# A change to a kernel

A Trainium2 kernel in raw Bass. Each change is traced through the code before it is run; then its result is given, and at the end why.

## The inputs

From the reference program:

~~~python
D_MODEL = 1024
BATCH = 1
SEQ = 1024
DEPTH = 1
MIX_WIDTH = D_MODEL
CONV_WIDTH = MIX_WIDTH // 2
CONV_GROUPS = 8
CONV_K = 3
RET_WIDTH = MIX_WIDTH - CONV_WIDTH
RET_HEADS = 4
RET_HEAD_DIM = RET_WIDTH // RET_HEADS
RET_CHUNK = 128
ROPE_BASE = 10000.0
D_FF = 4 * D_MODEL
NORM_EPS = 1e-6
IN_COLS = 3 * CONV_WIDTH + 4 * RET_WIDTH
DEPTH_2 = 2
N_MIXERS = 2
CONV_K_2 = 4
EPS = 1e-6
M_INNER = 2 * D_MODEL
M_HEADS = 4
M_DV = M_INNER // M_HEADS
M_DK = M_DV // 2
M_CHUNK = 64
R_WIDTH = 3 * D_MODEL // 2
R_BLOCKS = 8
R_BS = R_WIDTH // R_BLOCKS
LRU_C = 8.0
N_A = (DEPTH_2 + 1) // 2
N_B = DEPTH_2 // 2
_drawn_inputs = setup_inputs
def setup_inputs(seed=0):
    out = dict(first_inputs(seed))
    for name, value in second_inputs(seed + 1).items():
        if name != "x":
            out[name + "_2"] = value
    return out
def setup_inputs(seed=0):
    import zlib
    import numpy as np
    out = dict(_drawn_inputs(seed))
    spreads = {}
    factors = {'m_b_i_2': 64.0,
     'm_skip_2': 3.599,
     'r_b_a_2': 39.77,
     'r_b_x_2': 23.819,
     'm_norm_w_2': 3.074}
    for name, (base, spread) in spreads.items():
        noise = np.random.default_rng([zlib.crc32(name.encode()), seed]).standard_normal(out[name].shape)
        drawn = base * np.exp(spread * noise) if base else spread * noise
        out[name] = __import__('jax').numpy.asarray(drawn.astype(out[name].dtype))
    for name, factor in factors.items():
        out[name] = (out[name] * factor).astype(out[name].dtype)
    return out
~~~

## The kernel

This version passes the check below. Parts that the changes do not touch are left out, as marked.

~~~python
from contextlib import ExitStack
import concourse.bass as bass
from concourse import mybir
F32 = mybir.dt.float32
F32R = mybir.dt.float32r
ACT = mybir.ActivationFunctionType
ALU = mybir.AluOpType
ds = bass.ds
P = 128
D = 1024
S = 1024
KT = D // P
HALF = 512
EPS = 1e-6
# ... lines 15 to 21 stand in the diff
M_HEADS = 4
M_INNER = 2048
MT = M_INNER // P
# ... lines 25 to 28 left out
ROWS = M_HEADS * NCH
R_WIDTH = 1536
R_TILES = R_WIDTH // P
# ... lines 32 to 54 left out
    at, out = 0, {}
# ... lines 56 to 59 left out
UNIT0, UNITS = first_of(2)
PROJ0, _ = first_of(3)
AUX0, _ = first_of(4)
UNITS_OF = {row[0]: row[2] for row in PHASES}
PROJ_OF = {row[0]: row[3] for row in PHASES}
# ... lines 65 to 71 stand in the diff
       ("lam", R_TILES)]
VEC_AT = {}
# ... lines 74 to 85 left out
def from1(n):
    return n + 1
def from16(n):
    return n + 16
def build(nc, d):
    ctx = ExitStack()
    with ctx:
# ... lines 93 to 95 left out
        def sem(name):
            by_name[name] = ctx.enter_context(nc.semaphore(name))
            return by_name[name]
# ... lines 99 to 114 left out
        def place(name, shape, dt=F32, at=None):
            size = 4
            for n in shape[1:]:
                size *= n
            size = (size + 31) // 32 * 32
            where = top[0] if at is None else at
            t = nc.alloc_sbuf_tensor_at(name, list(shape), dt, offset=where)
            assert where + size <= end, (name, where + size - end)
            if at is None:
                top[0] += size
            return t, where + size
        def keep(name, shape, dt=F32):
# ... lines 127 to 133 left out
        ident = keep("ident", [P, P])
        identr = keep("identr", [P, P], F32R)
        ones = keep("ones", [P, P])
        eps = keep("eps", [P, 1])
        zero = keep("zero", [P, 1])
        onesr = keep("onesr", [P, 4], F32R)
# ... lines 140 to 144 left out
        def v(name, k=0, n=1):
            return vec[:, ds(VEC_AT[name] + k, n)]
        Ap = keep("tile_a", [P, 8 + S])
        A = Ap[:, 8:8 + S]
        B = keep("tile_b", [P, S])
        C = keep("tile_c", [P, S])
        Dt = keep("tile_d", [P, S])
        U_AT = top[0]
        Uh = keep("u_hi", [P, KT, S], F32R)
        Ul = keep("u_lo", [P, KT, S], F32R)
        V_AT = top[0]
# ... lines 156 to 158 left out
        def area(at, limit):
            cur = [at]
            def put(name, shape, dt=F32):
                t, cur[0] = place(name, shape, dt, at=cur[0])
# ... lines 163 to 168 stand in the diff
        QXh, QXl = put("qx_hi", [P, S], F32R), put("qx_lo", [P, S], F32R)
        Kth, Ktl = put("kt_hi", [P, S], F32R), put("kt_lo", [P, S], F32R)
# ... lines 171 to 178 left out
        Cp = put("conv_in", [P, 8 + S])
        put = area(V_AT, end)
        E = put("inner_e", [P, S])
# ... lines 182 to 202 left out
        cols = put("cols", [P, 5, ROWS])
        hc = put("head_cols", [P, 6, NCH])
        dlb = put("dlb", [P, ROWS])
        num = put("m_num", [P, DV])
        dcol = put("m_dcol", [P, 8])
# ... lines 208 to 241 left out
        Z3 = place("lru_z", [P, RT, S], F32, at=V_AT)[0]
        I3 = place("lru_i", [P, RT, S], F32, at=V_AT + 4 * RT * S)[0]
        PJ = ctx.enter_context(nc.psum_tensor("proj", [P, 2, 1024], F32))
# ... lines 245 to 250 stand in the diff
        w_used = [sem("w_used0"), sem("w_used1")]
        pj_full = [sem("pj_full0"), sem("pj_full1")]
# ... lines 253 to 262 stand in the diff
        rstd_ready = sem("rstd_ready")
        y_ready = sem("y_ready")
        u_rounded = sem("u_rounded")
# ... lines 266 to 268 left out
        x_scaled = sem("x_scaled")
        def use(phase, i, k):
            return slot_uses(UNIT0[phase], UNITS_OF[phase], i, k)
        def tile(phase, i, k):
            return slot_uses(PROJ0[phase], PROJ_OF[phase], i, k)
# ... lines 274 to 280 stand in the diff
        PE_SUMS = {p: (1, 3, 5, 7) if p in ("norm1", "norm4") else (7,) for p in NORMS}
        def sums_before(phase, t, by_pe):
            n = 0
            for p in NORMS:
                for u in range(1, 7):
                    if p == phase and u >= t:
                        return n
                    n += (u in PE_SUMS[p]) == by_pe
                if p == phase:
                    return n
        GREADY = dict(ret=1, conv=5, ffn=9, lru=41)
        block = ctx.enter_context(nc.Block())
        w_in = d["w_in"].rearrange("(t p) n -> p t n", p=P)
        w_out = d["w_out"].rearrange("(t p) n -> p t n", p=P)
        w_up = d["w_up"].rearrange("(t p) n -> p t n", p=P)
# ... lines 296 to 302 left out
        r_out = d["r_w_out"].rearrange("(t p) n -> p t n", p=P)
        def sems(names):
# ... lines 305 to 328 stand in the diff
                dst = raw[:, k % 2, :].rearrange("p (t n) -> p t n", n=width)[:, 0:src.shape[1], 0:src.shape[2]]
                sp.dma_start(dst, src).then_inc(w_loaded[k % 2], 16)
# ... lines 331 to 375 left out
            def head(i, last):
# ... lines 377 to 389 left out
                for k in range(2, 4):
                    load("mlstm", i, 4 + k, m_out[:, ds(i * VT, VT), k * 256:(k + 1) * 256], 256)
# ... lines 392 to 400 stand in the diff
            with sp.Fori(0, R_PAIRS) as i:
# ... lines 402 to 405 left out
                    load("lru", i, k, w[ds(i, 1), :, :].rearrange("a p (t n) -> (a p) t n", n=P), P)
# ... lines 407 to 417 stand in the diff
            pool.wait_ge(consts_r, 4)
            def split_unit(s, n):
                pool.wait_ge(w_loaded[s], 16 * n + 16)
                pool.wait_ge(w_used[s], n + 1)
                nc.gpsimd.tensor_tensor(wh[:, s, :], raw[:, s, :], zero[:, 0:1].broadcast_to([P, 1024]),
                                        ALU.add).then_inc(w_rounded, 1)
# ... lines 424 to 430 stand in the diff
                        pool.wait_ge(sq_ready, first + t + 1)
                        nc.gpsimd.tensor_tensor(C[:, :], C[:, :], (A, B)[t % 2][:, :], ALU.add) \
# ... lines 433 to 439 stand in the diff
                        nc.gpsimd.tensor_tensor(Ul[:, t, :], (A, B, C)[t % 3][:, :], Uh[:, t, :].bitcast(F32),
                                                ALU.subtract).then_inc(u_ready[1], 1)
            def split_units(first, after):
                with pool.Fori(0, (after - first) // 2 - 1) as i:
                    split_unit(1, i + first // 2)
                    split_unit(0, i + (first // 2 + 1))
                split_unit(1, after // 2 - 1)
            norm("norm1", 0)
            split_units(0, UNIT0["norm2"])
# ... lines 449 to 456 stand in the diff
                for hf in range(2):
                    tok = slice(hf * HALF, (hf + 1) * HALF)
                    pool.wait_ge(h["h_kt0hi"], 2 * i + (hf + 1))
# ... lines 460 to 490 left out
                    nc.gpsimd.tensor_tensor(I3[:, t, :], I3[:, t, :], A[:, :], ALU.mult).then_inc(l["l_ix"], 1)
# ... lines 492 to 506 left out
        def _(pe):
# ... lines 508 to 519 left out
            def start_aux(phase, i, k):
                pe.wait_ge(ax_free[k % 2], aux(phase, i, k))
# ... lines 522 to 540 left out
            def down(phase, i, k0, p0, gh, gl, kts, ready=None, closes_first=True):
                s = k0 % 2
                start_unit(phase, i, k0)
                for kt in range(kts):
                    if ready is not None:
                        pe.wait_ge(g_ready, ready + kt + 1)
                    for j in range(2):
                        if kt == 0:
                            start_tile(phase, i, p0 + j)
                        for h2 in range(2):
                            tok = slice(h2 * HALF, (h2 + 1) * HALF)
# ... lines 552 to 559 left out
            def down_rest(phase, i, k0, p0, gh, gl, kts):
                for k in range(1, 4):
# ... lines 562 to 568 stand in the diff
                own = PE_SUMS[phase]
                for t in own[:-1] + ("C",) + own[-1:]:
                    if t == "C":
                        pe.wait_ge(sq_added, sums_before(phase, 8, False))
                    else:
                        pe.wait_ge(sq_ready, first + t + 1)
# ... lines 575 to 594 stand in the diff
                up("ret", i, 1, 1)
                up("ret", i, 2, 2)
# ... lines 597 to 603 left out
                pe.wait_ge(pj_free[0], tile("ret", i, 2) + 1)
# ... lines 605 to 651 left out
            norm_sums("norm2")
            with pe.Fori(0, FF_BLOCKS) as i:
# ... lines 654 to 660 stand in the diff
            for k in range(2):
                start_unit("gate", 0, k)
                for q in range(4):
                    kt = 4 * k + q
                    pe.wait_ge(*u_wait("norm4")(kt))
                    for j in range(2):
# ... lines 667 to 673 stand in the diff
                for k in range(6):
                    up("inner", i, k, k)
# ... lines 676 to 687 left out
                    start_tile("mlstm", i, p)
# ... lines 689 to 721 left out
                    pe.wait_ge(pj_free[kk], tile("mlstm", i, 6 + kk) + 1)
# ... lines 723 to 739 left out
                    pe.wait_ge(pj_free[s], tile("mlstm", i, 6 + s) + 1)
# ... lines 741 to 809 left out
            with pe.Fori(0, R_PAIRS) as i:
# ... lines 811 to 814 left out
                for k in range(2):
                    s = k
                    start_unit("lru", i, 4 + k)
                    for t in range(RT):
# ... lines 819 to 821 left out
                        for q in qs:
                            for j in range(2):
                                tok = slice(j * HALF, (j + 1) * HALF)
# ... lines 825 to 828 left out
                        ins.then_inc(pj_full[p % 2], 1)
# ... lines 830 to 843 stand in the diff
            def fn(out, in_, func, scale=1.0, bias=0.0):
                return nc.scalar.activation(out, in_, func, bias=bias, scale=scale)
            def norm(phase):
                first = 8 * NORMS.index(phase)
                for t in range(KT):
                    if phase == "norm4":
                        act.wait_ge(x_scaled, t + 1)
                    elif phase == "norm1":
                        for s in range(2):
                            act.wait_ge(pj_free[s], tile("read", 0, 6) + 1)
                    else:
                        ph, i, p = SOURCE[phase]
                        act.wait_ge(pj_free[t % 2], tile(ph, i, p + t) + 1)
                    if t >= 3:
# ... lines 858 to 881 stand in the diff
                act.wait_ge(s, 4)
            with act.Fori(0, RET_HEADS) as i:
                for q in range(2):
                    act.wait_ge(pj_full[q], tile("ret", i, q) + 1)
# ... lines 886 to 896 left out
                act.wait_ge(pj_full[0], tile("ret", i, 2) + 1)
# ... lines 898 to 910 left out
                fn(A[:, :], AX[:, 0, :], ACT.Square).then_inc(ax_free[0], 1)
                act.wait_ge(pj_full[1], tile("ret", i, 3) + 1)
# ... lines 913 to 921 stand in the diff
                for cc in range(2):
                    p = 3 * cc
                    act.wait_ge(pj_full[p % 2], tile("conv", i, p) + 1)
                    act.wait_ge(c["c_n"], from1(2 * i + cc))
                    fn(B[:, :], PJ[:, p % 2, :], ACT.Copy).then_inc(pj_free[p % 2], 1)
                    p = 3 * cc + 2
# ... lines 928 to 936 stand in the diff
                        .then_inc(g_rounded, 1)
            norm("norm2")
# ... lines 939 to 954 left out
                act.wait_ge(pj_full[k], tile("gate", 0, k) + 1)
                fn(GR[:, k * HALF:(k + 1) * HALF], PJ[0:2 * M_HEADS, k, 0:HALF], ACT.Identity, 1.0, mbif[:, :]).then_inc(pj_free[k], 1)
            for k in range(2):
                act.wait_ge(pj_free[k], tile("gate", 0, k) + 1)
# ... lines 959 to 984 left out
            with act.Fori(0, MT // 2) as i:
                for jj in range(2):
# ... lines 987 to 989 left out
                    act.wait_ge(pj_full[s], tile("inner", i, p) + 1)
# ... lines 991 to 993 left out
                    act.wait_ge(pj_free[s], tile("inner", i, p) + 1)
# ... lines 995 to 1004 left out
                    act.wait_ge(pj_full[s], tile("inner", i, p + 1) + 1)
# ... lines 1006 to 1008 left out
                    act.wait_ge(pj_full[s], tile("inner", i, p + 2) + 1)
                    act.wait_ge(m["st_o"], from16(32 * i + 16 * jj))
                    fn(O[:, :], PJ[:, s, :], ACT.Sigmoid).then_inc(pj_free[s], 1)
                    act.wait_ge(pj_free[s], tile("inner", i, p + 2) + 1)
                    act.dma_start(o_kept[ds(j, 1), :, :].rearrange("a p s -> (a p) s"), O[:, :]) \
                        .then_inc(m["st_o"], 16)
                    act.wait_ge(m["m_zs"], from1(2 * i + (jj + 1)))
                    act.dma_start(zs_kept[ds(j, 1), :, :].rearrange("a p s -> (a p) s"), Q[:, :]) \
                        .then_inc(m["st_zs"], 16)
# ... lines 1018 to 1027 stand in the diff
            def head(i, last):
                act.wait_ge(pj_full[1], tile("mlstm", i, 0))
# ... lines 1030 to 1032 left out
                    act.wait_ge(pj_full[p % 2], tile("mlstm", i, p) + 1)
# ... lines 1034 to 1038 left out
                    act.wait_ge(pj_full[kk], tile("mlstm", i, 4 + kk) + 1)
# ... lines 1040 to 1043 left out
                    act.wait_ge(pj_full[kk], tile("mlstm", i, 6 + kk) + 1)
# ... lines 1045 to 1059 left out
                for step in range(NCH + 2):
# ... lines 1061 to 1075 left out
                    if step >= 2:
                        n = step - 2
                        act.wait_ge(h["h_y"], from1(NCH * i + (n + 1)))
                        fn(GXh[:, :, n * P:(n + 1) * P], yy[:, :].rearrange("p (t s) -> p t s", t=VT),
                           ACT.Copy).then_inc(h["h_yhi"], 1)
                if not last:
                    for u in range(4):
# ... lines 1083 to 1088 stand in the diff
            norm("norm5")
            with act.Fori(0, R_PAIRS) as i:
# ... lines 1091 to 1139 left out
        def _(dve):
            raise_starts(dve, "dve")
            V = nc.vector
            def tt(out, a, b, op=ALU.mult):
                return V.tensor_tensor(out, a, b, op)
            def stt(out, a, s, b, op0=ALU.mult, op1=ALU.add):
                return V.scalar_tensor_tensor(out=out, in0=a, scalar=s, in1=b, op0=op0, op1=op1)
# ... lines 1147 to 1152 stand in the diff
                    for t in range(KT):
                        stt(X[:, t, :], X[:, t, :], v(g, t), Dt[:, :], ALU.mult, ALU.mult).then_inc(x_scaled, 1)
                    return
                for t in range(KT):
                    if t >= 3:
                        dve.wait_ge(u_ready[(t - 3) % 2], UREADY[phase] // 2 + (t - 3) // 2 + 1)
                    stt((A, B, C)[t % 3][:, :], X[:, t, :], v(g, t), Dt[:, :], ALU.mult, ALU.mult) \
                        .then_inc(y_ready, 1)
                    if t % 2 == 1:
                        u = t - 1
                        dve.wait_ge(u_rounded, UREADY[phase] + u + 1)
                        lo(Ul[:, u, :], (A, B, C)[u % 3][:, :], Uh[:, u, :]).then_inc(u_ready[0], 1)
            def add_down_tile(phase, i, p0, t):
                s = (p0 + t) % 2
                dve.wait_ge(pj_full[s], tile(phase, i, p0 + t) + 1)
                tt(X[:, t, :], PJ[:, s, :], X[:, t, :], ALU.add).then_inc(pj_free[s], 1)
            def add_down(phase, i, p0):
                for t in range(KT):
# ... lines 1171 to 1183 stand in the diff
            with dve.Fori(0, RET_HEADS) as i:
                for q in range(2):
                    scale = 1.0 if q == 0 else float(P) ** -0.5
                    dve.wait_ge(pj_full[q], tile("ret", i, q) + 1)
# ... lines 1188 to 1190 left out
                    dve.wait_ge(pj_free[q], tile("ret", i, q) + 1)
# ... lines 1192 to 1216 left out
                for n in range(NCH - 1):
# ... lines 1218 to 1221 left out
                        ins.then_inc(r["r_state"], 1)
                    else:
# ... lines 1224 to 1229 stand in the diff
                dve.wait_ge(pj_free[1], tile("ret", i, 3) + 1)
                tt(C[:, :], C[:, :], Dt[:, :]).then_inc(r["r_y"], 1)
                dve.wait_ge(g_rounded, i + (GREADY["ret"] + 1))
# ... lines 1233 to 1240 left out
            with dve.Fori(0, 2) as i:
                for cc in range(2):
                    q = 2 * i + cc
                    p = 3 * cc + 1
                    dve.wait_ge(pj_full[p % 2], tile("conv", i, p) + 1)
# ... lines 1246 to 1260 stand in the diff
                    dve.wait_ge(g_rounded, 2 * i + (GREADY["conv"] + cc + 1))
                    tt(Gl[:, ds(q, 1), :].rearrange("p a s -> p (a s)"), Dt[:, :],
# ... lines 1263 to 1266 left out
            with dve.Fori(0, FF_BLOCKS) as i:
                for k in range(5):
                    if k < 4:
                        T = (A, B)[k % 2]
# ... lines 1271 to 1325 left out
            with dve.Fori(0, MT // 2) as i:
                for jj in range(2):
                    j = 2 * i + jj
                    p = 3 * jj
# ... lines 1330 to 1341 stand in the diff
                    dve.wait_ge(m["st_zs"], from16(32 * i + 16 * jj))
# ... lines 1343 to 1350 stand in the diff
                    .then_inc(h["h_xsplit"], 1)
            def head(i, last):
# ... lines 1353 to 1392 left out
                for step in range(NCH + 2):
# ... lines 1394 to 1402 left out
                    if 1 <= step <= NCH:
                        n = step - 1
                        g = NCH * i + n
                        dve.wait_ge(h["h_qc"], from1(g + 1))
                        V.tensor_scalar(dcol[:, 0:1], AX[:, 1, 0:1], hc[:, 2, n:n + 1], AX[:, 1, 2:3], ALU.mult,
# ... lines 1408 to 1424 stand in the diff
                        dve.wait_ge(h["h_hh"], from1(g + 1))
                        V.bn_stats(bst[:, 0:6], hh[:, :]).then_inc(h["h_st"], 1)
                        dve.wait_ge(h["h_st"], g + 1)
# ... lines 1428 to 1440 left out
                    if 1 <= step <= NCH:
# ... lines 1442 to 1445 left out
                        V.tensor_scalar(hh[:, :], hh[:, :], mst[:, 0:1], mst[:, 3:4], ALU.subtract, ALU.mult) \
                            .then_inc(h["h_hn"], 1)
                for t in range(KT):
# ... lines 1449 to 1456 stand in the diff
            norm("norm5")
            V.memset(Ap[:, 0:8], 0.0).then_inc(l["l_pad"], 1)
            dve.wait_ge(l["l_pad"], 1)
            with dve.Fori(0, R_PAIRS) as i:
                for t in range(RT):
                    j = 3 * i + t
# ... lines 1463 to 1474 stand in the diff
                def minus_rest(t):
                    dve.wait_ge(l["l_aa"], 3 * i + (t + 1))
                    stt(R3[:, t, :], R3[:, t, :], 1.0, Dt[:, :], ALU.add, ALU.mult).then_inc(l["l_e"], 1)
# ... lines 1478 to 1481 left out
                for t in range(RT):
# ... lines 1483 to 1493 left out
                    tt(B[:, :], Z3[:, t, :], R3[:, t, :]).then_inc(l["l_y"], 1)
                    if t < RT - 1:
# ... lines 1496 to 1508 stand in the diff
    from concourse.bass_utils import run_bass_kernel_spmd
    arrays = {k: np.asarray(v) for k, v in inputs.items()}
# ... lines 1511 to 1534 left out
    const = {
# ... lines 1536 to 1541 left out
        "xi": np.broadcast_to(xi[None], (P, RET_HEADS, P)),
        "negmask": np.where(diff >= 0, 0.0, -1e30),
# ... lines 1544 to 1550 stand in the diff
        "rba": arrays["r_b_a_2"][0], "rbx": arrays["r_b_x_2"][0], "lam": arrays["r_lam_2"][0],
    }
    packed = {k: columns(a) for k, a in vectors.items()}
    packed["zeta"] = zeta.T
# ... lines 1555 to 1561 stand in the diff
        "r_w_in": arrays["r_w_in_2"][0], "r_w_out": arrays["r_w_out_2"][0],
        "gate_a": gate_weight(arrays["r_w_a_2"][0]), "gate_x": gate_weight(arrays["r_w_x_2"][0]),
# ... lines 1564 to 1574 left out
~~~

## The check

Each version is built for the chip and then run in the instruction-level simulator with its race detector on. The run must end, and the outputs must be finite and agree with the reference within bounds. A version can fail by a data race, a semaphore race, a deadlock, NaN or inf, wrong values, a read of memory that it has not written, or a refusal by the build. The simulator fills memory that was never written with NaN and refuses most reads of bytes that still belong to an earlier tile.

## Change 1, to the kernel above

~~~diff
--- before.py
+++ after.py
@@ -15,7 +15,7 @@
 RET_HEADS = 4
 CONV_TILES = 4
 CHUNK = 128
-CONSTS = 9 * 16
+CONSTS = 8 * 16
 NCH = S // CHUNK
 RET_COL = 1536
 FF_BLOCKS = 8
@@ -65,7 +65,7 @@
 AUX_OF = {row[0]: row[4] for row in PHASES}
 def slot_uses(first, per, i, k):
     return first // 2 + (per // 2) * i + k // 2
-VEC = [("n1g", KT), ("n2g", KT), ("n3g", KT), ("n4g", KT), ("n5g", KT), ("n6g", KT),
+VEC = [("n1g", KT), ("n2g", KT), ("n3g", KT), ("n4g", KT), ("n5g", KT),
        ("cnw", 3 * CONV_TILES), ("cng", CONV_TILES), ("rng", RET_HEADS), ("zeta", RET_HEADS),
        ("chunk_decay", RET_HEADS), ("mcw", 4 * MT), ("mcb", MT), ("mnw", MT), ("msk", MT),
        ("rcw", 4 * R_TILES), ("rcb", R_TILES), ("rba", R_TILES), ("rbx", R_TILES),
@@ -163,6 +163,9 @@
                 assert cur[0] <= limit, (name, cur[0] - limit)
                 return t
             return put
+        XT = place("tokens", [P, S // P, D], F32, at=U_AT)[0]
+        gain6 = place("gain6", [P, D], F32, at=V_AT)[0]
+        rcol = place("rstd6", [P, 2, 2 * (S // P)], F32, at=V_AT + 4 * D)[0]
         put = area(X_AT, X_END)
         Qh, Ql = put("q_hi", [P, S], F32R), put("q_lo", [P, S], F32R)
         Kh, Kl = put("k_hi", [P, S], F32R), put("k_lo", [P, S], F32R)
@@ -245,6 +248,7 @@
         AX = ctx.enter_context(nc.psum_tensor("aux", [P, 2, 1024], F32))
         consts = sem("consts")
         consts_r = sem("consts_r")
+        ident_loaded = sem("ident_loaded")
         w_loaded = [sem("w_loaded0"), sem("w_loaded1")]
         w_rounded = sem("w_rounded")
         w_split = [sem("w_split0"), sem("w_split1")]
@@ -253,10 +257,13 @@
         pj_free = [sem("pj_free0"), sem("pj_free1")]
         ax_full = [sem("ax_full0"), sem("ax_full1")]
         ax_free = [sem("ax_free0"), sem("ax_free1")]
-        xt_loaded = [sem("xt_loaded0"), sem("xt_loaded1")]
+        xt_loaded = [sem("xt_loaded%d" % t) for t in range(4)]
         x_spilled = sem("x_spilled")
         x_back = [sem("x_back0"), sem("x_back1"), sem("x_back2")]
-        out_stored = [sem("out_stored0"), sem("out_stored1")]
+        out_stored = sem("out_stored")
+        gain6_loaded = sem("gain6_loaded")
+        r6_root = sem("r6_root")
+        r6_ready = sem("r6_ready")
         sq_ready = sem("sq_ready")
         sq_used = sem("sq_used")
         sq_added = sem("sq_added")
@@ -274,7 +281,7 @@
         def aux(phase, i, k):
             return slot_uses(AUX0[phase], AUX_OF[phase], i, k)
         NORMS = ["norm1", "norm2", "norm3", "norm4", "norm5", "norm6"]
-        GAINS = dict(norm1="n1g", norm2="n2g", norm3="n3g", norm4="n4g", norm5="n5g", norm6="n6g")
+        GAINS = dict(norm1="n1g", norm2="n2g", norm3="n3g", norm4="n4g", norm5="n5g")
         SOURCE = dict(norm1=("read", 0, 0), norm2=("conv_down", 0, 0), norm3=("ffn", FF_BLOCKS - 1, 4),
                       norm5=("mlstm", M_HEADS - 1, 8), norm6=("lru", R_PAIRS - 1, 12))
         UREADY = dict(norm1=0, norm2=8, norm4=16, norm5=24)
@@ -305,24 +312,23 @@
             return {n: sem(n) for n in names.split()}
         r = sems("r_swapped r_sin r_rotated r_qhi r_qlo r_qx r_qxhi r_qxlo r_khi r_klo "
                  "r_kthi r_vthi r_smhi r_smlo r_state r_shi r_slo r_rstd r_y1 r_y")
-        c = sems("c_pad c_0 c_1 c_2 c_sq c_rstd c_n")
+        c = sems("c_pad c_taps c_sq c_rstd c_n")
         f_sq = sem("f_sq")
-        m = sems("m_pad m_c0 m_c1 m_c2 m_conv m_xc m_zn m_zs st_xm st_xc st_zn st_zs st_o "
+        m = sems("m_pad m_taps m_conv m_xc m_zn m_zs st_xm st_xc st_zn st_zs st_o "
                  "g_stored g_back ga_exp ga_abs ga_step ga_last ga_lastback ga_m ga_mback ga_rows ga_exps "
                  "ga_dl lam_abs lam_exp")
         h = sems("h_x0 h_x1 h_xround h_xsplit h_vhi h_qhi h_khi h_hc h_diag h_w "
                  "h_smhi h_smlo h_c h_chi h_clo0 h_clo1 h_den h_och h_znc h_zsc "
-                 "h_s0 h_sw h_kt0hi h_kt1hi h_kt0lo h_kt1lo h_qc h_sv h_cu h_t1 h_num h_d0 h_d1 h_d2 h_oT h_hh h_st h_st2 h_std h_rs h_hn h_hnT "
+                 "h_s0 h_sw h_kt0hi h_kt1hi h_kt0lo h_kt1lo h_qc h_sv h_cu h_t1 h_num h_dsteps h_oT h_hh h_st h_st2 h_std h_rs h_hn h_hnT "
                  "h_y1 h_y h_yhi h_done")
-        l = sems("l_pad l_c0 l_c1 l_c2 l_xc l_xchi l_xclo l_a l_th l_aa l_e l_sqrt l_x l_ix l_bt "
+        l = sems("l_pad l_taps l_xc l_xchi l_xclo l_a l_th l_aa l_e l_sqrt l_x l_ix l_bt "
                  "l_h l_y")
         @block.sync
         def _(sp):
-            for t in range(8):
-                if t >= 2:
-                    sp.wait_ge(pj_full[t % 2], t // 2)
-                sp.dma_start((B, C)[t % 2][:, :], d["x"][t * P:(t + 1) * P, :]) \
-                    .then_inc(xt_loaded[t % 2], 16)
+            for q in range(4):
+                sp.dma_start(XT[:, 2 * q:2 * q + 2, :],
+                             d["x"][2 * q * P:(2 * q + 2) * P, :].rearrange("(t p) n -> p t n", p=P)) \
+                    .then_inc(xt_loaded[q], 16)
             def load(phase, i, k, src, width):
                 n = use(phase, i, k)
                 sp.wait_ge(w_split[k % 2], from1(n))
@@ -392,9 +398,12 @@
                 if not last:
                     sp.wait_ge(h["h_done"], from1(NCH * i + NCH))
                     stage_x(i + 1, xm_kept, 0)
-            for name in ("st_xm", "st_xc", "st_zn", "st_zs", "st_o"):
+            for name in ("st_xm", "st_zn"):
                 sp.wait_ge(m[name], from16(16 * MT))
+            sp.wait_ge(m["m_conv"], from1(MT))
             stage_x(0, xm_kept, 0)
+            for name in ("st_xc", "st_zs", "st_o"):
+                sp.wait_ge(m[name], from16(16 * MT))
             with sp.Fori(0, M_HEADS - 1) as i:
                 head(i, False)
             head(M_HEADS - 1, True)
@@ -407,11 +416,12 @@
                 for k in range(1, 3):
                     load("lru", i, 5 + k, r_in[:, :, ds(i * 384 + (R_WIDTH + k * P), P)], P)
                 load_down("lru", i, 8, r_out, i * RT, RT)
+            sp.wait_ge(pj_full[1], tile("write", 0, 0))
+            sp.dma_start(gain6[:, :], d["gain6"]).then_inc(gain6_loaded, 16)
             for t in range(8):
                 sp.wait_ge(pj_free[t % 2], tile("write", 0, t) + 1)
-                sp.dma_start(d["out"][t * P:(t + 1) * P, :], (B, C)[t % 2][:, :]).then_inc(out_stored[t % 2], 16)
-            for s in out_stored:
-                sp.wait_ge(s, 64)
+                sp.dma_start(d["out"][t * P:(t + 1) * P, :], XT[:, t, :]).then_inc(out_stored, 16)
+            sp.wait_ge(out_stored, 16 * 8)
         @block.gpsimd
         def _(pool):
             raise_starts(pool, "pool")
@@ -424,7 +434,7 @@
                 pool.wait_ge(w_rounded, 2 * n + (s + 1))
                 nc.gpsimd.tensor_tensor(wl[:, s, :], raw[:, s, :], wh[:, s, :].bitcast(F32),
                                         ALU.subtract).then_inc(w_split[s], 1)
-            def norm(phase, unit=None):
+            def norm(phase, unit=None, count=1):
                 first = 8 * NORMS.index(phase)
                 for t in range(1, 7):
                     if t not in PE_SUMS[phase]:
@@ -433,7 +443,8 @@
                             .then_inc(sq_added, 1)
                         pool.wait_ge(sq_added, sums_before(phase, t + 1, False))
                 if unit is not None:
-                    split_unit(0, unit // 2)
+                    for s in range(count):
+                        split_unit(s, unit // 2)
                 if phase in UREADY:
                     for t in range(1, KT, 2):
                         pool.wait_ge(u_rounded, UREADY[phase] + t + 1)
@@ -449,8 +460,10 @@
             norm("norm2", UNIT0["ffn"])
             split_units(UNIT0["ffn"], UNIT0["norm3"])
             norm("norm3")
-            norm("norm4", UNIT0["gate"])
-            split_units(UNIT0["gate"], UNIT0["mlstm"])
+            norm("norm4", UNIT0["gate"], 2)
+            with pool.Fori(UNIT0["inner"] // 2, UNIT0["mlstm"] // 2) as i:
+                for s in range(2):
+                    split_unit(s, i)
             with pool.Fori(0, M_HEADS) as i:
                 for k in range(6):
                     split_unit(k % 2, use("mlstm", i, k))
@@ -562,7 +575,7 @@
                     start_unit(phase, i, k0 + k)
                     for j in range(2):
                         project(phase, i, k0 + k, p0 + 2 * k + j, gh, gl, kts, 256, j * P, closes=j == 0)
-            def norm_sums(phase):
+            def norm_sums(phase, closes=False):
                 first = 8 * NORMS.index(phase)
                 for j in range(2):
                     start_aux(phase, 0, j)
@@ -575,20 +588,23 @@
                     for j in range(2):
                         ins = mm(AX[:, j, 0:HALF], ones[:, :], (C if t == "C" else B)[:, j * HALF:(j + 1) * HALF],
                                  start=t == (own[:-1] + ("C",))[0], stop=t == 7)
+                        if closes and t == (own[:-1] + ("C",))[0] and j == 0:
+                            ins.then_inc(w_used[1], 1)
                         if t == 7:
                             ins.then_inc(ax_full[j], 1)
                         elif j == 1 and t != "C":
                             ins.then_inc(sq_used, 1)
             u_wait = lambda phase: (lambda kt: (u_ready[kt % 2], UREADY[phase] // 2 + kt // 2 + 1))
-            pe.wait_ge(consts, CONSTS)
-            pe.wait_ge(consts_r, 4)
+            pe.wait_ge(ident_loaded, 16)
             for t in range(8):
-                pe.wait_ge(xt_loaded[t % 2], 16 * (t // 2 + 1))
+                pe.wait_ge(xt_loaded[t // 2], 16)
                 start_tile("read", 0, t)
                 for kt in range(KT):
                     ins = nc.tensor.transpose(PJ[:, t % 2, kt * P:(kt + 1) * P],
-                                              (B, C)[t % 2][:, kt * P:(kt + 1) * P], ident[:, :])
+                                              XT[:, t, kt * P:(kt + 1) * P], ident[:, :])
                 ins.then_inc(pj_full[t % 2], 1)
+            pe.wait_ge(consts, CONSTS)
+            pe.wait_ge(consts_r, 4)
             norm_sums("norm1")
             with pe.Fori(0, RET_HEADS) as i:
                 up("ret", i, 0, 0, u_wait("norm1"))
@@ -654,7 +670,7 @@
                 for k in range(4):
                     up("ffn", i, k, k, u_wait("norm2") if k == 0 else None)
                 down("ffn", i, 4, 4, Gh, Gl, 4, GREADY["ffn"] + 4 * i)
-            norm_sums("norm3")
+            norm_sums("norm3", closes=True)
             norm_sums("norm4")
             for j in range(2):
                 start_tile("gate", 0, j)
@@ -667,7 +683,7 @@
                         tok = slice(j * HALF, (j + 1) * HALF)
                         ins = mm3(PJ[:, j, 0:HALF], wh[:, k, q * P:(q + 1) * P], wl[:, k, q * P:(q + 1) * P],
                                   Uh[:, kt, tok], Ul[:, kt, tok], kt == 0, kt == KT - 1,
-                                  1 - k if q == 0 and j == 0 else None)
+                                  0 if k == 1 and q == 0 and j == 0 else None)
                         if kt == KT - 1:
                             ins.then_inc(pj_full[j], 1)
             with pe.Fori(0, MT // 2) as i:
@@ -830,14 +846,26 @@
                 for k in range(1, 3):
                     up("lru", i, 5 + k, 9 + k)
                 down("lru", i, 8, 12, G3h, G3l, RT, GREADY["lru"] + 3 * i)
-            norm_sums("norm6")
-            pe.wait_ge(x_scaled, 16)
-            for t in range(8):
+            def turn(t):
                 start_tile("write", 0, t)
                 for kt in range(KT):
                     ins = nc.tensor.transpose(PJ[:, t % 2, kt * P:(kt + 1) * P], X[:, kt, t * P:(t + 1) * P],
                                               ident[:, :])
                 ins.then_inc(pj_full[t % 2], 1)
+            for s in range(2):
+                pe.wait_ge(pj_free[s], tile("write", 0, 0))
+            for t in range(2):
+                turn(t)
+            start_aux("norm6", 0, 0)
+            pe.wait_ge(sq_added, sums_before("norm6", 8, False))
+            pe.wait_ge(sq_ready, 8 * NORMS.index("norm6") + 8)
+            for t in range(8):
+                tok = slice(t * P, (t + 1) * P)
+                mm(AX[:, 0, 2 * t:2 * t + 2], C[:, tok], ones[:, 0:2], start=True, stop=False)
+                ins = mm(AX[:, 0, 2 * t:2 * t + 2], B[:, tok], ones[:, 0:2], start=False, stop=True)
+            ins.then_inc(ax_full[0], 1)
+            for t in range(2, 8):
+                turn(t)
         @block.scalar
         def _(act):
             raise_starts(act, "act")
@@ -858,24 +886,29 @@
                         by_pe = t - 2 in PE_SUMS[phase]
                         act.wait_ge(sq_used if by_pe else sq_added, sums_before(phase, t - 1, by_pe))
                     fn((A, B)[t % 2][:, :] if t else C[:, :], X[:, t, :], ACT.Square).then_inc(sq_ready, 1)
+                if phase == "norm6":
+                    act.wait_ge(ax_full[0], aux(phase, 0, 0) + 1)
+                    act.wait_ge(pj_full[1], tile("write", 0, 0))
+                    fn(rcol[:, 0, :], AX[:, 0, 0:2 * (S // P)], ACT.Sqrt, 1.0 / D, eps[:, 0:1]) \
+                        .then_inc(r6_root, 1)
+                    return
                 for j in range(2):
                     at = slice(j * HALF, (j + 1) * HALF)
                     act.wait_ge(ax_full[j], aux(phase, 0, j) + 1)
-                    fn(C[:, at], AX[:, j, 0:HALF], ACT.Ln, 1.0 / D, eps[:, 0:1]).then_inc(ax_free[j], 1)
-                    act.wait_ge(ax_free[j], aux(phase, 0, j) + 1)
-                    fn(Dt[:, at], C[:, at], ACT.Exp, -0.5).then_inc(rstd_ready, 1)
+                    fn(C[:, at], AX[:, j, 0:HALF], ACT.Sqrt, 1.0 / D, eps[:, 0:1]).then_inc(ax_free[j], 1)
                 if phase in UREADY:
                     for t in range(KT):
                         act.wait_ge(y_ready, UREADY[phase] + t + 1)
                         fn(Uh[:, t, :], (A, B, C)[t % 3][:, :], ACT.Copy).then_inc(u_rounded, 1)
             for dst, name in ((ident, "ident"), (ones, "ones"), (group64, "group64"), (vec, "vec"),
                               (mbif, "mbif"), (cos, "cos"), (sin, "sin"), (decay, "decay"), (xi, "xi")):
-                act.dma_start(dst[tuple(slice(None) for _ in dst.shape)], d[name]).then_inc(consts, 16)
-            act.wait_ge(consts, CONSTS)
-            act.wait_ge(consts_r, 4)
+                act.dma_start(dst[tuple(slice(None) for _ in dst.shape)], d[name]) \
+                    .then_inc(ident_loaded if name == "ident" else consts, 16)
             for s in range(2):
                 act.wait_ge(pj_free[s], tile("read", 0, 6) + 1)
             act.dma_start(x_kept, X[:, :, :]).then_inc(x_spilled, 16)
+            act.wait_ge(consts, CONSTS)
+            act.wait_ge(consts_r, 4)
             norm("norm1")
             act.wait_ge(x_spilled, 16)
             for s in u_ready:
@@ -913,9 +946,7 @@
                 fn(Dt[:, :], PJ[:, 1, :], ACT.Silu).then_inc(pj_free[1], 1)
                 act.wait_ge(ax_full[1], aux("ret", i, 5) + 1)
                 act.wait_ge(r["r_slo"], i + 1)
-                fn(B[:, :], AX[:, 1, :], ACT.Ln, 1.0 / P, eps[:, 0:1]).then_inc(ax_free[1], 1)
-                act.wait_ge(ax_free[1], aux("ret", i, 5) + 1)
-                fn(B[:, :], B[:, :], ACT.Exp, -0.5).then_inc(r["r_rstd"], 1)
+                fn(B[:, :], AX[:, 1, :], ACT.Sqrt, 1.0 / P, eps[:, 0:1]).then_inc(ax_free[1], 1)
                 act.wait_ge(r["r_y"], i + 1)
                 fn(Gh[:, ds(i, 1), :].rearrange("p a s -> p (a s)"), C[:, :], ACT.Copy).then_inc(g_rounded, 1)
             with act.Fori(0, 2) as i:
@@ -928,9 +959,7 @@
                     act.wait_ge(pj_free[p % 2], tile("conv", i, p) + 1)
                     fn(B[:, :], Dt[:, :], ACT.Square).then_inc(c["c_sq"], 1)
                     act.wait_ge(ax_full[cc], aux("conv", i, cc) + 1)
-                    fn(B[:, :], AX[:, cc, :], ACT.Ln, 1.0 / 64, eps[:, 0:1]).then_inc(ax_free[cc], 1)
-                    act.wait_ge(ax_free[cc], aux("conv", i, cc) + 1)
-                    fn(B[:, :], B[:, :], ACT.Exp, -0.5).then_inc(c["c_rstd"], 1)
+                    fn(B[:, :], AX[:, cc, :], ACT.Sqrt, 1.0 / 64, eps[:, 0:1]).then_inc(ax_free[cc], 1)
                     act.wait_ge(pj_full[1], tile("conv", i, 0))
                     act.wait_ge(c["c_n"], from1(2 * i + (cc + 1)))
                     fn(Gh[:, ds(2 * i + cc, 1), :].rearrange("p a s -> p (a s)"), Dt[:, :], ACT.Copy) \
@@ -1018,10 +1047,6 @@
                     act.wait_ge(m["m_zn"], from1(2 * i + (jj + 1)))
                     act.dma_start(zn_kept[ds(j, 1), :, :].rearrange("a p s -> (a p) s"), B[:, :]) \
                         .then_inc(m["st_zn"], 16)
-            act.wait_ge(ax_full[0], aux("gate", 0, 0) + 1)
-            fn(cols[:, :, :].rearrange("p q r -> p (q r)"), AX[:, 0, 0:5 * ROWS], ACT.Copy).then_inc(ax_free[0], 1)
-            act.wait_ge(ax_full[1], aux("gate", 0, 1) + 1)
-            fn(dlb[:, :], AX[:, 1, 0:ROWS], ACT.Copy).then_inc(ax_free[1], 1)
             def stage(i, u):
                 act.wait_ge(h["h_x%d" % (u % 2)], 64 * i + 16 * (u // 2 + 1))
                 fn((XMh, GXh)[u // VT][:, u % VT, :], (A, B)[u % 2][:, :], ACT.Copy).then_inc(h["h_xround"], 1)
@@ -1083,6 +1108,10 @@
                         stage(i + 1, u)
             for u in range(4):
                 stage(0, u)
+            act.wait_ge(ax_full[0], aux("gate", 0, 0) + 1)
+            fn(cols[:, :, :].rearrange("p q r -> p (q r)"), AX[:, 0, 0:5 * ROWS], ACT.Copy).then_inc(ax_free[0], 1)
+            act.wait_ge(ax_full[1], aux("gate", 0, 1) + 1)
+            fn(dlb[:, :], AX[:, 1, 0:ROWS], ACT.Copy).then_inc(ax_free[1], 1)
             with act.Fori(0, M_HEADS - 1) as i:
                 head(i, False)
             head(M_HEADS - 1, True)
@@ -1147,6 +1176,10 @@
             def lo(out, whole, hi):
                 return V.tensor_tensor(out, whole, hi.bitcast(F32), ALU.subtract)
             def norm(phase):
+                for j in range(2):
+                    at = slice(j * HALF, (j + 1) * HALF)
+                    dve.wait_ge(ax_free[j], aux(phase, 0, j) + 1)
+                    V.reciprocal(Dt[:, at], C[:, at]).then_inc(rstd_ready, 1)
                 dve.wait_ge(rstd_ready, 2 * NORMS.index(phase) + 2)
                 g = GAINS[phase]
                 if phase not in UREADY:
@@ -1171,13 +1204,14 @@
                     add_down_tile(phase, i, p0, t)
             V.memset(eps[:, :], EPS).then_inc(consts_r, 1)
             V.memset(zero[:, :], 0.0).then_inc(consts_r, 1)
-            dve.wait_ge(consts, CONSTS)
+            dve.wait_ge(ident_loaded, 16)
             V.tensor_copy(identr[:, :], ident[:, :]).then_inc(consts_r, 1)
-            V.tensor_copy(onesr[:, :], ones[:, 0:4]).then_inc(consts_r, 1)
             for t in range(8):
                 dve.wait_ge(pj_full[t % 2], tile("read", 0, t) + 1)
                 V.tensor_copy(X[:, :, t * P:(t + 1) * P], PJ[:, t % 2, :].rearrange("p (k s) -> p k s", k=KT)) \
                     .then_inc(pj_free[t % 2], 1)
+            dve.wait_ge(consts, CONSTS)
+            V.tensor_copy(onesr[:, :], ones[:, 0:4]).then_inc(consts_r, 1)
             norm("norm1")
             dve.wait_ge(x_spilled, 16)
             by_chunk = lambda a: a[:, :].rearrange("p (n s) -> p n s", n=NCH)
@@ -1224,6 +1258,8 @@
                         ins.then_inc(ax_free[1], 1)
                 dve.wait_ge(r["r_shi"], i + 1)
                 lo(Kl[:, :], B[:, :], Kh[:, :]).then_inc(r["r_slo"], 1)
+                dve.wait_ge(ax_free[1], aux("ret", i, 5) + 1)
+                V.reciprocal(B[:, :], B[:, :]).then_inc(r["r_rstd"], 1)
                 dve.wait_ge(r["r_rstd"], i + 1)
                 stt(C[:, :], C[:, :], v("rng", i), B[:, :], ALU.mult, ALU.mult).then_inc(r["r_y1"], 1)
                 dve.wait_ge(r["r_y1"], i + 1)
@@ -1246,15 +1282,17 @@
                     dve.wait_ge(pj_free[(p - 1) % 2], tile("conv", i, p - 1) + 1)
                     tt(Cp[:, 8:8 + S], PJ[:, p % 2, :], B[:, :]).then_inc(pj_free[p % 2], 1)
                     dve.wait_ge(pj_free[p % 2], tile("conv", i, p) + 1)
-                    V.tensor_scalar(Dt[:, :], Cp[:, 6:6 + S], v("cnw", q), None, ALU.mult).then_inc(c["c_0"], 1)
-                    dve.wait_ge(c["c_0"], 2 * i + (cc + 1))
-                    stt(Dt[:, :], Cp[:, 7:7 + S], v("cnw", CONV_TILES + q), Dt[:, :]).then_inc(c["c_1"], 1)
-                    dve.wait_ge(c["c_1"], 2 * i + (cc + 1))
-                    stt(Dt[:, :], Cp[:, 8:8 + S], v("cnw", 2 * CONV_TILES + q), Dt[:, :]).then_inc(c["c_2"], 1)
-                    dve.wait_ge(c["c_2"], 2 * i + (cc + 1))
+                    V.tensor_scalar(Dt[:, :], Cp[:, 6:6 + S], v("cnw", q), None, ALU.mult).then_inc(c["c_taps"], 1)
+                    dve.wait_ge(c["c_taps"], 6 * i + (3 * cc + 1))
+                    stt(Dt[:, :], Cp[:, 7:7 + S], v("cnw", CONV_TILES + q), Dt[:, :]).then_inc(c["c_taps"], 1)
+                    dve.wait_ge(c["c_taps"], 6 * i + (3 * cc + 2))
+                    stt(Dt[:, :], Cp[:, 8:8 + S], v("cnw", 2 * CONV_TILES + q), Dt[:, :]).then_inc(c["c_taps"], 1)
+                    dve.wait_ge(c["c_taps"], 6 * i + (3 * cc + 3))
                     p = 3 * cc + 2
                     dve.wait_ge(pj_full[p % 2], tile("conv", i, p) + 1)
                     tt(Dt[:, :], PJ[:, p % 2, :], Dt[:, :]).then_inc(pj_free[p % 2], 1)
+                    dve.wait_ge(ax_free[cc], aux("conv", i, cc) + 1)
+                    V.reciprocal(B[:, :], B[:, :]).then_inc(c["c_rstd"], 1)
                     dve.wait_ge(c["c_rstd"], 2 * i + (cc + 1))
                     dve.wait_ge(pj_free[p % 2], tile("conv", i, p) + 1)
                     stt(Dt[:, :], Dt[:, :], v("cng", q), B[:, :], ALU.mult, ALU.mult).then_inc(c["c_n"], 1)
@@ -1330,12 +1368,12 @@
                     dve.wait_ge(pj_free[p % 2], tile("inner", i, p) + 1)
                     dve.wait_ge(m["m_xc"], from1(2 * i + jj))
                     V.tensor_scalar(E[:, :], Ap[:, 5:5 + S], v("mcw", j), v("mcb", j), ALU.mult, ALU.add) \
-                        .then_inc(m["m_c0"], 1)
-                    dve.wait_ge(m["m_c0"], 2 * i + (jj + 1))
-                    stt(E[:, :], Ap[:, 6:6 + S], v("mcw", MT + j), E[:, :]).then_inc(m["m_c1"], 1)
-                    dve.wait_ge(m["m_c1"], 2 * i + (jj + 1))
-                    stt(E[:, :], Ap[:, 7:7 + S], v("mcw", 2 * MT + j), E[:, :]).then_inc(m["m_c2"], 1)
-                    dve.wait_ge(m["m_c2"], 2 * i + (jj + 1))
+                        .then_inc(m["m_taps"], 1)
+                    dve.wait_ge(m["m_taps"], 6 * i + (3 * jj + 1))
+                    stt(E[:, :], Ap[:, 6:6 + S], v("mcw", MT + j), E[:, :]).then_inc(m["m_taps"], 1)
+                    dve.wait_ge(m["m_taps"], 6 * i + (3 * jj + 2))
+                    stt(E[:, :], Ap[:, 7:7 + S], v("mcw", 2 * MT + j), E[:, :]).then_inc(m["m_taps"], 1)
+                    dve.wait_ge(m["m_taps"], 6 * i + (3 * jj + 3))
                     stt(E[:, :], Ap[:, 8:8 + S], v("mcw", 3 * MT + j), E[:, :]).then_inc(m["m_conv"], 1)
                     dve.wait_ge(pj_free[(p + 1) % 2], tile("inner", i, p + 1) + 1)
                     dve.wait_ge(m["m_xc"], from1(2 * i + (jj + 1)))
@@ -1343,8 +1381,6 @@
                     stt(Q[:, :], Fx[:, :], v("msk", j), H[:, :], ALU.mult, ALU.mult).then_inc(m["m_zs"], 1)
                     dve.wait_ge(m["st_zn"], from16(32 * i + 16 * jj))
                     V.tensor_scalar(B[:, :], H[:, :], v("mnw", j), None, ALU.mult).then_inc(m["m_zn"], 1)
-            for s in range(2):
-                dve.wait_ge(ax_free[s], aux("gate", 0, s) + 1)
             def stage(i, u):
                 dve.wait_ge(h["h_xround"], 8 * i + (u + 1))
                 lo((XMl, GXl)[u // VT][:, u % VT, :], (A, B)[u % 2][:, :], (XMh, GXh)[u // VT][:, u % VT, :]) \
@@ -1408,17 +1444,17 @@
                                         ALU.add).then_inc(h["h_den"], 1)
                         dve.wait_ge(h["h_den"], from1(g + 1))
                         V.tensor_scalar(dcol[:, 3:4], dcol[:, 0:1], -1.0, hc[:, 3, n:n + 1], ALU.mult,
-                                        ALU.max).then_inc(h["h_d0"], 1)
+                                        ALU.max).then_inc(h["h_dsteps"], 1)
                         dve.wait_ge(h["h_t1"], from1(g + 1))
                         dve.wait_ge(h["h_sv"], g + 1)
                         tt(num[:, :], PJ[:, 0, DV:2 * DV], t1[:, :], ALU.add).then_inc(h["h_num"], 1)
-                        dve.wait_ge(h["h_d0"], g + 1)
-                        tt(dcol[:, 1:2], dcol[:, 0:1], dcol[:, 3:4], ALU.max).then_inc(h["h_d1"], 1)
-                        dve.wait_ge(h["h_d1"], g + 1)
-                        V.reciprocal(dcol[:, 2:3], dcol[:, 1:2]).then_inc(h["h_d2"], 1)
+                        dve.wait_ge(h["h_dsteps"], 3 * g + 1)
+                        tt(dcol[:, 1:2], dcol[:, 0:1], dcol[:, 3:4], ALU.max).then_inc(h["h_dsteps"], 1)
+                        dve.wait_ge(h["h_dsteps"], 3 * g + 2)
+                        V.reciprocal(dcol[:, 2:3], dcol[:, 1:2]).then_inc(h["h_dsteps"], 1)
                         dve.wait_ge(h["h_oT"], from1(g + 1))
                         dve.wait_ge(h["h_num"], from1(g + 1))
-                        dve.wait_ge(h["h_d2"], g + 1)
+                        dve.wait_ge(h["h_dsteps"], 3 * g + 3)
                         dve.wait_ge(h["h_hnT"], from1(g))
                         stt(hh[:, :], num[:, :], dcol[:, 2:3], PJ[:, 1, 0:DV], ALU.mult, ALU.mult) \
                             .then_inc(h["h_hh"], 1)
@@ -1449,8 +1485,12 @@
                     add_down_tile("mlstm", i, 8, t)
                     if t % 2 == 0 and not last:
                         stage(i + 1, t // 2)
+            for name in ("st_xc", "st_zs", "st_o"):
+                dve.wait_ge(m[name], from16(16 * MT))
             for u in range(4):
                 stage(0, u)
+            for s in range(2):
+                dve.wait_ge(ax_free[s], aux("gate", 0, s) + 1)
             with dve.Fori(0, M_HEADS - 1) as i:
                 head(i, False)
             head(M_HEADS - 1, True)
@@ -1463,12 +1503,12 @@
                     dve.wait_ge(pj_free[t % 2], tile("lru", i, t) + 1)
                     dve.wait_ge(l["l_xclo"], from1(3 * i + t))
                     V.tensor_scalar(B[:, :], Ap[:, 5:5 + S], v("rcw", j), v("rcb", j), ALU.mult, ALU.add) \
-                        .then_inc(l["l_c0"], 1)
-                    dve.wait_ge(l["l_c0"], 3 * i + (t + 1))
-                    stt(B[:, :], Ap[:, 6:6 + S], v("rcw", R_TILES + j), B[:, :]).then_inc(l["l_c1"], 1)
-                    dve.wait_ge(l["l_c1"], 3 * i + (t + 1))
-                    stt(B[:, :], Ap[:, 7:7 + S], v("rcw", 2 * R_TILES + j), B[:, :]).then_inc(l["l_c2"], 1)
-                    dve.wait_ge(l["l_c2"], 3 * i + (t + 1))
+                        .then_inc(l["l_taps"], 1)
+                    dve.wait_ge(l["l_taps"], 9 * i + (3 * t + 1))
+                    stt(B[:, :], Ap[:, 6:6 + S], v("rcw", R_TILES + j), B[:, :]).then_inc(l["l_taps"], 1)
+                    dve.wait_ge(l["l_taps"], 9 * i + (3 * t + 2))
+                    stt(B[:, :], Ap[:, 7:7 + S], v("rcw", 2 * R_TILES + j), B[:, :]).then_inc(l["l_taps"], 1)
+                    dve.wait_ge(l["l_taps"], 9 * i + (3 * t + 3))
                     stt(B[:, :], Ap[:, 8:8 + S], v("rcw", 3 * R_TILES + j), B[:, :]).then_inc(l["l_xc"], 1)
                     dve.wait_ge(l["l_xchi"], 3 * i + (t + 1))
                     lo(XCl[:, t, :], B[:, :], XCh[:, t, :]).then_inc(l["l_xclo"], 1)
@@ -1496,13 +1536,14 @@
                         minus_rest(t + 1)
                     low(t)
                 add_down("lru", i, 12)
-            norm("norm6")
+            dve.wait_ge(r6_root, 1)
+            V.reciprocal(rcol[:, 1, :], rcol[:, 0, :]).then_inc(r6_ready, 1)
+            dve.wait_ge(r6_ready, 1)
+            dve.wait_ge(gain6_loaded, 16)
             for t in range(8):
-                T = (B, C)[t % 2]
                 dve.wait_ge(pj_full[t % 2], tile("write", 0, t) + 1)
-                if t >= 2:
-                    dve.wait_ge(out_stored[t % 2], 16 * (t // 2))
-                V.tensor_copy(T[:, :], PJ[:, t % 2, :]).then_inc(pj_free[t % 2], 1)
+                stt(XT[:, t, :], PJ[:, t % 2, :], rcol[:, 1, 2 * t:2 * t + 1], gain6[:, :], ALU.mult, ALU.mult) \
+                    .then_inc(pj_free[t % 2], 1)
 def kernel(**inputs):
     import numpy as np
     import concourse.bacc as bacc
@@ -1544,7 +1585,7 @@
     }
     vectors = {
         "n1g": arrays["norm1_g"], "n2g": arrays["norm2_g"], "n3g": arrays["final_norm_g"],
-        "n4g": arrays["ln_g_2"][0], "n5g": arrays["ln_g_2"][1], "n6g": arrays["final_g_2"],
+        "n4g": arrays["ln_g_2"][0], "n5g": arrays["ln_g_2"][1],
         "cnw": arrays["conv_w"], "cng": arrays["conv_norm_g"], "rng": arrays["ret_norm_g"],
         "mcw": arrays["m_conv_w_2"][0], "mcb": arrays["m_conv_b_2"][0], "mnw": arrays["m_norm_w_2"][0],
         "msk": arrays["m_skip_2"][0], "rcw": arrays["r_conv_w_2"][0], "rcb": arrays["r_conv_b_2"][0],
@@ -1555,7 +1596,7 @@
     packed["chunk_decay"] = np.broadcast_to(np.exp(log_gamma * CHUNK)[None], (P, RET_HEADS))
     feeds = {k: np.ascontiguousarray(a, dtype=f32) for k, a in const.items()}
     feeds |= {
-        "x": arrays["x"][0], "w_in": arrays["w_in"], "w_out": arrays["w_out"], "w_up": arrays["w_up"],
+        "x": arrays["x"][0], "gain6": np.broadcast_to(arrays["final_g_2"], (P, D)), "w_in": arrays["w_in"], "w_out": arrays["w_out"], "w_up": arrays["w_up"],
         "w_down": arrays["w_down"], "m_w_in": arrays["m_w_in_2"][0],
         "m_w_q": arrays["m_w_q_2"][0].reshape(M_INNER, DK), "m_w_k": arrays["m_w_k_2"][0].reshape(M_INNER, DK),
         "m_w_v": arrays["m_w_v_2"][0].reshape(M_INNER, DV), "m_w_out": arrays["m_w_out_2"][0],
~~~

### Trace

1. Hunks in order.
- `CONSTS` 9 to 8 transfers; `n6g` leaves `VEC`.
- New SBUF views `XT` (at U_AT), `gain6` (V_AT) and `rcol` (V_AT + 4096).
- Semaphores: `ident_loaded`, four `xt_loaded`, one `out_stored`, `gain6_loaded`, `r6_root`, `r6_ready`. Tap and denominator semaphores are merged into `c_taps`, `m_taps`, `l_taps`, `h_dsteps`.
- SP: four input loads; split store waits before `stage_x`; gain load; output from `XT`.
- Pool: both gate units are split inside norm4, then a loop over inner units.
- PE: early read transposes; `closes` in norm3; gate closes only slot 0; token-wise norm6 sums between write transposes.
- ACT: Ln/Exp become Sqrt; early spill; gate-column copies move after `stage`.
- DVE: reciprocals; later `onesr`; moved gate waits and new store waits; scaled output.
- Host: `gain6` replaces `n6g`.

2. Constants. Nine DMAs are issued. `ident` goes to `ident_loaded` (16), the other eight to `consts` (128 = CONSTS). `consts_r` receives eps, zero, identr, onesr, still four. Could the Pool wait for four starve the read phase? The reads need only SP, PE and DVE, and DVE reaches `onesr` after its eight copies. No cycle.

3. Input. q=0 fills `XT[:,0:2,:]`, q=3 fills `XT[:,6:8,:]`. PE at t=0 and 1 waits `xt_loaded[0]`, at t=7 `xt_loaded[3]`, each with one DMA. XT is 8*1024*4 = 32768 bytes, exactly the size of `Uh`. The first `Uh` write is ACT's after `y_ready`, which follows all eight DVE copies, which follow the transposes. The spill waits `tile("read",0,6)+1` = 4 frees on each slot, the whole of X. Closed.

4. Norms 1 to 5. ACT writes C from AX and increments `ax_free[j]`; DVE waits `aux(phase,0,j)+1`, writes Dt, and adds two to `rstd_ready`. norm1 waits 2, norm5 waits 10, with ten increments in all. Can norm4's first square overwrite C while norm3's reciprocal reads it? It waits `x_scaled` 1, issued after `rstd_ready` 6. Can Dt be rewritten under norm3's scaling? norm4's `ax_free` lies behind squares that waited all eight `x_scaled`. Both close. Sqrt(mean+eps) followed by a reciprocal is the same quantity as Exp(-0.5 Ln).

5. Retention. ACT overwrites B after `r_slo`, which DVE increments before its new wait. DVE then waits `ax_free[1]` at aux 5, inverts B, increments `r_rstd` and waits on it. Next trip's ACT work follows `r_y`, later than the B read. Convolution: ACT's Sqrt follows the PE sum; DVE waits `ax_free[cc]` after its product, then `c_rstd`. The next B write waits `c_n`. DVE has emitted Dt's producer before blocking, so no cycle forms.

6. Merged counts. Conv i=0, cc=0: 1, 2, 3; i=1, cc=1: 10, 11, 12, the total of twelve. Inner last trip i=7, jj=1: 46, 47, 48. LRU i=0, t=2 gives 7, 8, 9, with stride 9 for three tiles. `h_dsteps` at g=0 uses 1, 2, 3 and at g=31 uses 94, 95, 96. Each step waits the previous increment. Omitted uses of the old names cannot be judged.

7. Gate slots. Starting a unit closes the other slot, so `split_unit(1,n)` needs `w_used[1] >= n+1`, formerly given by gate unit 0. Now norm3's first sum gives it. For norm3 `PE_SUMS` is (7,), so the first item is "C", and j==0 makes exactly one increment. Is wh slot 1 idle then? All FFN matmuls precede it, and the Trainium skill page on TensorE says matmuls complete in program order. Gate k=0 passes None and k=1 closes slot 0, so the count is neither doubled nor missing. Pool then handles inner pairs from UNIT0["inner"]//2, first waiting slot 0 (closed by gate k=1), then slot 1 (closed by inner unit 0). The `w_rounded` order remains 0, 1.

8. Inner to mLSTM. SP refills A and B early. Their readers are the A store (`st_xm`), the B store (`st_zn`) and the DVE taps over `Ap` (`m_conv`). Is `from1(MT)` attainable? The printed increments are 16; the start raise stands in omitted lines, as do ACT's `m_conv` waits. ACT refilling `Ap` on each trip needs the preceding convolution's count, a form that starts from one, but this is not printed. `stage` for u=0..3 writes XMh on ACT and XMl on DVE. DVE waits `st_xc`, `st_zs`, `st_o` first; ACT does not. XMh's address is in omitted lines, so no overlap with those stores' sources can be shown.

9. Gate columns. ACT copies them after `stage(0,0..3)`, which depends on SP loads. DVE performs its staging before waiting for `ax_free`, so this order has no loop. SP waits the remaining stores before `head`, and ACT issued them all beforehand.

10. norm6. PE waits both `pj_free` at the write base, so every residual add is done, then turns tiles 0 and 1 without DVE. It waits the Pool total and all eight squares: C holds tiles 0..6, B tile 7. For t=0 output is AX columns 0:2, for t=7 14:16. Operands are [128,128] and [128,2], giving one sum per token partition. Does `start=True` at t=1 harm t=0? The PSUM page says the flag clears bits, not data, and t=0's pair is complete. ACT reads columns 0:16 after the single `ax_full[0]` increment. DVE then frees tile 0, which turn(2) needs; tiles 0 and 1 were filled before the sums, so no deadlock.

11. `gain6` and `rcol` lie over Z3 tiles 0 and 1. SP and ACT wait `pj_full[1]` at the write base, meaning the last LRU down tile, whose operands come after the Z3 product behind `l_y`. DVE waits `gain6_loaded`. `XT` now overwrites Uh: PE's projections precede the write tiles in order. The `stt` has one PSUM input (PJ), one SBUF tensor and a per-token scalar `rcol[:,1,2t]`; it is legal. The removed x scaling is replaced by this factor and the feature gain along the free dimension. SP stores after `pj_free`, and the last wait is 128 for eight transfers. No buffer is reused.

12. No printed line gives a failure. The riskiest new access is the early staging in A, B and XMh. A and B are closed by `st_xm`, `st_zn` and `m_conv`; the omitted XMh address and `m_conv` start leave some doubt. The forecast is that it passes.

Verdict before the run: it passes the check (chance of passing: 80 in 100).

### Result

The version passed the check.

## Why change 1 passed

A near version failed with a data race:

~~~text
RaceCondition: Single-core race (core 0)
WRITE(x_res_49) without proper synchronization with prior op READ(x_res_49) which is PE instruction #12742, but this WRITE is only synchronized with PE instructions through #12734.
Prior Instruction I-5226 :  PE Matmult out=[dt.float32@proj_set+896:[[2048, 128], [1, 128]]] in=[dt.float32@ident_53_set:[[128, 128], [1, 128]], dt.float32@x_res_49_set+7168:[[8192, 128], [1, 128]]] start_tensor_calc=True stop_tensor_calc=True is_transpose=True tile_size=(128, 128) tile_position=(0, 0)  update:S[pj_full0]++1
[cut]
~~~

From that version to this one:

~~~diff
--- before.py
+++ after.py
@@ -853,4 +853,6 @@
                                               ident[:, :])
                 ins.then_inc(pj_full[t % 2], 1)
+            for s in range(2):
+                pe.wait_ge(pj_free[s], tile("write", 0, 0))
             for t in range(2):
                 turn(t)
~~~

The easiest place to break is `turn(0)`, now run before the norm6 sums. It transposes `X[:, kt, 0:128]` for all eight `kt`, while DVE's last residual adds write X through both PJ slots. Down tile 7 is p = 12 + 7 = 19, slot 1, so a wait on slot 0 alone does not cover `X[:, 7, :]`.

The line that closes it is `pe.wait_ge(pj_free[s], tile("write", 0, 0))` for both s. `add_down_tile` increments `pj_free[s]` from the instruction that writes X, so that value on each slot means all eight adds are complete. The old kernel had `pe.wait_ge(x_scaled, 16)` and the norm6 sums ahead of the transposes.

The near version lacks only those two lines. Its message names a PE transpose into `proj_set+896` reading `x_res_49_set+7168`: 7 * 128 and 7 * 1024, so slot 0, `kt` = 7, t = 0. The unordered write is likely DVE's add into `X[:, 7, :]`; it had waited for PE only through #12734, eight short of #12742. `start_tile` is not printed; the message fits its waiting on slot 0 only. The rule comes from the message: the X write and the transpose's read need an order between engines. The Trainium skill's overview likewise says engines are ordered only by semaphores. Neither version was run on a chip.

The trace in hindsight. Step 10 decided it: "PE waits both `pj_free` at the write base, so every residual add is done". That is exactly what the near version lacks.

Step 2 is false in "The reads need only SP, PE and DVE": ACT issues the `ident` transfer that raises `ident_loaded`, for which PE and DVE wait. ACT issues it first, without a printed wait before it, so the conclusion holds.

Steps 8 and 12 rested on left-out lines, the XMh address and the start value of `m_conv`. The pass settles both doubts for the simulator only. Step 12 ranked the early staging as riskiest, while the near version broke at step 10's access.

To carry over. When transposes of a residual move ahead of a norm whose waits covered its last updates, check that the reader's waits cover the final update, whichever PSUM slot it uses, not only the updates on the slot it is about to fill.
